# A change to a kernel

A Trainium2 kernel in Tile. Each change is traced through the code before it is run; then its result is given, and at the end why.

## The inputs

From the reference program:

~~~python
D_MODEL = 1024
BATCH = 1
SEQ = 512
DEPTH = 2
GRID_W = 64
CTX_LEN = 256
N_HEADS = 8
N_KV_HEADS = 2
HEAD_DIM = 64
Q_GROUP = N_HEADS // N_KV_HEADS
WINDOW = 128
ATTN_BLOCK = 128
ROPE_THETA = 10000.0
D_SSM = D_MODEL // 2
SSM_GROUP = 16
N_SSM_GROUPS = D_SSM // SSM_GROUP
SSM_STATE = 64
N_EXPERT_GROUPS = 4
EXPERTS_PER_GROUP = 8
N_EXPERTS = N_EXPERT_GROUPS * EXPERTS_PER_GROUP
TOP_K = 2
D_EXPERT = D_MODEL // 2
MOE_BLOCK = 128
Q_W = N_HEADS * HEAD_DIM
KV_W = N_KV_HEADS * HEAD_DIM
D_IN = Q_W + 2 * KV_W + D_SSM + 2 * D_MODEL
EPS = 1e-6
NEG_INF = -1e30
F32 = jnp.float32
kernel_name = 'hybrid_s5_swa_hmoe_prefix'
_drawn_inputs = setup_inputs
def setup_inputs(seed: int = 0) -> dict:
    key = jax.random.key(seed)
    ks = iter(jax.random.split(key, 40))
    nrm = lambda shape: jax.random.normal(next(ks), shape, F32)
    L2 = (DEPTH, 2, N_SSM_GROUPS)
    return {
        'x': nrm((BATCH, SEQ, D_MODEL)),
        'c': nrm((BATCH, D_MODEL)),
        'ctx': nrm((BATCH, CTX_LEN, D_MODEL)),
        'c_ctx': nrm((D_MODEL,)),
        'w_mod': nrm((DEPTH, D_MODEL, 6 * D_MODEL)) * (0.5 * D_MODEL ** -0.5),
        'b_mod': nrm((DEPTH, 6 * D_MODEL)) * 0.01,
        'g_norm1': 1.0 + 0.01 * nrm((DEPTH, D_MODEL)),
        'g_norm2': 1.0 + 0.01 * nrm((DEPTH, D_MODEL)),
        'w_in': nrm((DEPTH, D_MODEL, D_IN)) * D_MODEL ** -0.5,
        'attn_sink': 0.1 * nrm((DEPTH, N_HEADS)),
        'ssm_lam_re': -0.5 + 0.01 * nrm(L2 + (SSM_STATE,)),
        'ssm_lam_im': jnp.pi * jnp.arange(SSM_STATE, dtype=F32) + 0.01 * nrm(L2 + (SSM_STATE,)),
        'ssm_log_dt': jax.random.uniform(next(ks), L2, F32, minval=math.log(1e-3), maxval=math.log(1e-1)),
        'ssm_b_re': nrm(L2 + (SSM_STATE, SSM_GROUP)) * (2 * SSM_GROUP) ** -0.5,
        'ssm_b_im': nrm(L2 + (SSM_STATE, SSM_GROUP)) * (2 * SSM_GROUP) ** -0.5,
        'ssm_c_re': nrm(L2 + (SSM_GROUP, SSM_STATE)) * SSM_STATE ** -0.5,
        'ssm_c_im': nrm(L2 + (SSM_GROUP, SSM_STATE)) * SSM_STATE ** -0.5,
        'ssm_d': nrm((DEPTH, D_SSM)),
        'w_glu': nrm((DEPTH, D_SSM, D_SSM)) * D_SSM ** -0.5,
        'w_br_attn': nrm((DEPTH, Q_W, D_MODEL)) * Q_W ** -0.5,
        'w_br_ssm': nrm((DEPTH, D_SSM, D_MODEL)) * D_SSM ** -0.5,
        'w_out': nrm((DEPTH, D_MODEL, D_MODEL)) * D_MODEL ** -0.5,
        'w_router_group': nrm((DEPTH, D_MODEL, N_EXPERT_GROUPS)) * D_MODEL ** -0.5,
        'w_router_expert': nrm((DEPTH, D_MODEL, N_EXPERTS)) * D_MODEL ** -0.5,
        'w_exp_gate': nrm((DEPTH, N_EXPERTS, D_MODEL, D_EXPERT)) * D_MODEL ** -0.5,
        'w_exp_up': nrm((DEPTH, N_EXPERTS, D_MODEL, D_EXPERT)) * D_MODEL ** -0.5,
        'w_exp_down': nrm((DEPTH, N_EXPERTS, D_EXPERT, D_MODEL)) * D_EXPERT ** -0.5,
        'g_final': 1.0 + 0.01 * nrm((D_MODEL,)),
    }
def setup_inputs(seed=0):
    import zlib
    import numpy as np
    out = dict(_drawn_inputs(seed))
    spreads = {}
    factors = {'b_mod': 3.569,
     'g_norm1': 8.0,
     'g_norm2': 4.457,
     'attn_sink': 8.0,
     'ssm_lam_re': 8.0,
     'ssm_lam_im': 3.062,
     'ssm_log_dt': 3.433,
     'ssm_b_re': 3.676,
     'ssm_b_im': 3.594,
     'ssm_c_re': 3.769,
     'ssm_c_im': 4.125,
     'g_final': 6.238}
    for name, (base, spread) in spreads.items():
        noise = np.random.default_rng([zlib.crc32(name.encode()), seed]).standard_normal(out[name].shape)
        drawn = base * np.exp(spread * noise) if base else spread * noise
        out[name] = __import__('jax').numpy.asarray(drawn.astype(out[name].dtype))
    for name, factor in factors.items():
        out[name] = (out[name] * factor).astype(out[name].dtype)
    return out
~~~

## The kernel

This version passes the check below. Parts that the changes do not touch are left out, as marked.

~~~python
import math
from contextlib import ExitStack
import concourse.bass as bass
import concourse.tile as tile
from concourse import mybir
from concourse.bass import ds
F32 = mybir.dt.float32
F32R = mybir.dt.float32r
BF = mybir.dt.bfloat16
I32 = mybir.dt.int32
AF = mybir.ActivationFunctionType
OP = mybir.AluOpType
AX = mybir.AxisListType
ET = mybir.EngineType
D = 1024
S_LAT = 512
S_CTX = 256
NT = 6
DEPTH = 2
DIN = 3328
E_N = 32
DE = 512
CAP = 64
NB_MAX = 24
TWO_PI = 2.0 * math.pi
MAGIC = 12582912.0
EPS = 1e-6
C_ID = 0
C_J = 128
C_M01 = 256
C_EM = 384
C_EA = 401
C_R8 = 418
C_I64 = 426
C_EB = 490
C_TOK = 522
C_I24 = 528
C_ID16 = 552
C_K = 568
C_LT = 568
C_MP = 696
C_MN = 824
C_N = 952
O_U, O_K, O_V, O_Q, O_GS, O_GA = 0, 512, 640, 768, 1280, 2304
# ... lines 45 to 76 left out
def rope_table(np):
    f = 10000.0 ** (-np.arange(16, dtype=np.float64) / 16)
    t = np.arange(S_LAT)
    o = np.zeros((2, 2, 2, 2, 16, S_LAT), np.float32)
    for rc, pos in enumerate((t // 64, t % 64)):
        a = f[:, None] * pos[None, :]
        o[0, :, rc, :] = np.cos(a)
        o[1, :, rc, 0] = -np.sin(a)
        o[1, :, rc, 1] = np.sin(a)
    return o.reshape(2, 128, S_LAT).transpose(1, 0, 2)
def dap(ap, off, dims):
    return bass.AP(tensor=ap.tensor, offset=ap.offset + off, ap=[list(x) for x in dims])
N_MAIN, N_MT, N_MW, N_TEMP, N_LOW, N_PRE, N_FB = 24, 8, 6, 8, 7, 3, 4
def weave(*lists):
    items = []
    for n, lst in enumerate(lists):
        for i, f in enumerate(lst):
            items.append(((i + 0.5) / len(lst), n, i, f))
    for _, _, _, f in sorted(items, key=lambda t: t[:3]):
        f()
class K:
    def __init__(self, es, tc, d, dbg=None):
        self.tc, self.nc, self.d = tc, tc.nc, d
        self.dbg = dbg or {}
        self.flip = 0
        ent = es.enter_context
        self.const = ent(tc.tile_pool(name="const", bufs=1))
        self.main = ent(tc.tile_pool(name="main", bufs=1))
        self.temp = ent(tc.tile_pool(name="temp", bufs=N_TEMP))
        self.low = ent(tc.tile_pool(name="low", bufs=N_LOW))
        self.sm = ent(tc.tile_pool(name="sm", bufs=1))
        self.dram = ent(tc.tile_pool(name="scr", bufs=1, space=bass.MemoryType.DRAM))
        self.psum = ent(tc.tile_pool(name="ps", bufs=1, space=bass.MemoryType.PSUM))
    def m4(self, shape, name, dt=F32):
        return self.main.tile(shape, dt, tag="m4", name=name, bufs=N_MAIN)
    def mt(self, shape, name, dt=F32):
        return self.main.tile(shape, dt, tag="mt", name=name, bufs=N_MT)
    def mw(self, shape, name, dt=F32):
        return self.main.tile(shape, dt, tag="mw", name=name, bufs=N_MW)
    def t4(self, shape, name, dt=F32):
        return self.temp.tile(shape, dt, tag="t4", name=name)
    def s2k(self, shape, name, dt=F32):
        return self.low.tile(shape, dt, tag="s2k", name=name)
    def b1(self, name):
        return self.psum.tile([128, 512], F32, tag="b1", name=name, bufs=2)
    def a1(self, name):
        return self.psum.tile([128, 512], F32, tag="a1", name=name, bufs=2)
    def s2(self, name):
        return self.psum.tile([128, 1024], F32, tag="s2", name=name, bufs=2)
    def dma(self, out, in_):
        return self.nc.sync.dma_start(out, in_)
    def st(self, out, in_):
        return self.nc.scalar.dma_start(out, in_)
    def copy(self, out, in_):
        self.flip ^= 1
        if self.flip:
            return self.nc.vector.tensor_copy(out, in_)
        return self.nc.scalar.activation(out, in_, AF.Copy)
    def tap(self, name, ap):
        if name in self.dbg:
            self.nc.sync.dma_start(self.dbg[name], ap)
    def split(self, x, hi, lo, eng=None, scale=1.0):
        self.nc.scalar.activation(hi, x, AF.Copy, scale=scale)
        if scale != 1.0:
            self.nc.vector.scalar_tensor_tensor(lo, x, scale, hi.bitcast(F32), op0=OP.mult, op1=OP.subtract)
        else:
            (eng or self.nc.gpsimd).tensor_sub(lo, x, hi.bitcast(F32))
    def w3(self, src, shape, name, eng=None):
        raw = self.mw(shape, name)
        self.dma(raw, src)
        hi = self.mw(shape, name + "h", F32R)
        lo = self.mw(shape, name + "l", F32R)
        self.split(raw, hi, lo, eng)
        return hi, lo
    def w3h(self, src, name, eng=None):
        raw = self.s2k([128, 4, 128], name)
        self.dma(raw, src)
        w = self.mw([128, 2, 4, 128], name + "s", F32R)
        self.split(raw, w[:, 0], w[:, 1], eng)
        return w[:, 0], w[:, 1]
    def mm3(self, ps, w, x, start, stop):
        (wh, wl), (xh, xl) = w, x
        mm = self.nc.tensor.matmul
        mm(ps, wh, xh, start=start, stop=False)
        mm(ps, wh, xl, start=False, stop=False)
        mm(ps, wl, xh, start=False, stop=stop)
    def setup(self):
        nc, d = self.nc, self.d
        self.cT = self.const.tile([128, 8, 2], F32, name="cT")
        self.dma(self.cT, d["cc"])
        self.c = self.const.tile([128, C_K], F32, name="ctab")
        self.dma(self.c, d["const"][:, :C_K])
        c2 = self.s2k([128, C_N - C_K], "ctab2")
        self.dma(c2, d["const"][:, C_K:])
        self.ident = self.c[:, C_ID:C_ID + 128]
        self.bfc = self.const.tile([128, 4, 128], BF, name="bfc")
        nc.vector.tensor_copy(self.bfc[:, 0], self.ident)
        for i, o in ((1, C_MP), (2, C_MN), (3, C_LT)):
            nc.vector.tensor_copy(self.bfc[:, i], c2[:, o - C_K:o - C_K + 128])
        self.onesb = self.const.tile([128, 128], BF, name="onesb")
        nc.vector.memset(self.onesb, 1.0)
        self.cst = self.const.tile([128, 2], F32, name="cst")
        nc.vector.memset(self.cst[:, 0:1], EPS)
        nc.vector.memset(self.cst[:, 1:2], math.pi / 2)
        cs = self.const.tile([128, 8, 2], F32, name="cs")
        nc.scalar.activation(cs, self.cT, AF.Silu)
        self.ccT = self.const.tile([128, 8, 32], F32, name="ccT")
        nc.vector.tensor_copy(self.ccT.rearrange("p k (a r) -> p k a r", r=2),
                              cs[:, :, None, :].to_broadcast([128, 8, 16, 2]))
        self.ybuf = self.dram.tile([(E_N + NB_MAX) * CAP, D], F32, name="ybuf")
        self.xm = [self.dram.tile([NT * 128, D], F32, name=f"xm{l}") for l in range(DEPTH)]
        self.xo = self.dram.tile([NT * 128, D], F32, name="xo")
    def clear_overflow(self):
        z = self.t4([128, D], "zero")
        self.nc.vector.memset(z, 0.0)
        o = self.ybuf[E_N * CAP:].rearrange("(p a) d -> p a d", p=128)
        self.dma(o, z[:, None, :].to_broadcast([128, NB_MAX * CAP // 128, D]))
    def mod(self, l):
        nc, d = self.nc, self.d
        w = d["w_mod"][l].rearrange("(p k) n -> p k n", k=8)
        md = self.dram.tile([2, 6144], F32, name=f"md{l}")
        rounds = []
        for i in range(3):
            st = {}
            def part(kk, i=i, st=st):
                if kk == 0:
                    st["ps"] = self.s2("psmod")
                for k in (2 * kk, 2 * kk + 1):
                    wt = []
                    for q in range(2):
                        t = self.mw([128, 2, 512], "wm")
                        self.dma(t, w[:, k, (i * 4 + q * 2) * 512:(i * 4 + q * 2 + 2) * 512].rearrange("p (a n) -> p a n", a=2))
                        wt.append(t)
                    for q in range(4):
                        nc.tensor.matmul(st["ps"][32 * q:32 * q + 32, :512], self.ccT[:, k, :], wt[q // 2][:, q % 2],
                                         start=(k == 0), stop=(k == 7))
            p0 = 64 if i == 0 else 0
            def begin(i=i, st=st, p0=p0):
                st["b"] = self.s2k([128, 512], "brow")
                for q in range(4):
                    self.dma(st["b"][32 * q:32 * q + 32],
                             dap(d["b_mod"], l * 6144 + (i * 4 + q) * 512, [[0, 32], [1, 512]]))
                if i != 1:
                    st["g"] = self.s2k([128, 512], "grow")
                    for q in range(2):
                        self.dma(st["g"][p0 + 32 * q:p0 + 32 * q + 32],
                                 dap(d["g_norm1" if i == 0 else "g_norm2"], l * D + q * 512, [[0, 32], [1, 512]]))
            def end(i=i, st=st, p0=p0):
                if "b" not in st:
                    begin(i, st, p0)
                brow, gr = st["b"], st.get("g")
                row = self.s2k([128, 512], "modrow")
                nc.vector.tensor_add(row, st["ps"][:, :512], brow)
                if i != 1:
                    nc.vector.scalar_tensor_tensor(row[p0:p0 + 64], row[p0:p0 + 64], 1.0, gr[p0:p0 + 64],
                                                   op0=OP.add, op1=OP.mult)
                for q in range(4):
                    self.st(dap(md, (i * 4 + q) * 512, [[6144, 2], [1, 512]]), row[32 * q:32 * q + 2])
            rounds.append(([begin] if l == 0 and i == 0 else []) + [lambda kk=kk, part=part: part(kk) for kk in range(4)] + [end])
        return rounds, md
    def vload(self, t, md, r, v, act=False):
        (self.st if act else self.dma)(t, dap(md, r * 6144 + v * D, [[0, 128], [1, D]]))
        return t
    def vrow(self, md, r, v, name, al=None, act=False):
        return self.vload((al or self.m4)([128, D], name), md, r, v, act)
    def rstd(self, xt, st=None):
        nc = self.nc
        st = st if st is not None else self.sm.tile([128, 2], F32, tag="rstd", name="rstd", bufs=4)
        junk = self.s2k([128, D], "junk", BF)
        nc.scalar.activation(junk, xt, AF.Square, accum_out=st[:, 0:1])
        nc.scalar.activation(st[:, 1:2], st[:, 0:1], AF.Sqrt, scale=1.0 / D, bias=self.cst[:, 0:1])
        nc.vector.reciprocal(st[:, 1:2], st[:, 1:2])
        return st[:, 1:2]
    def norm_mod(self, xt, out, G, SH, rs=None, eng=None):
        nc = self.nc
        nc.vector.scalar_tensor_tensor(out, xt, self.rstd(xt) if rs is None else rs, G, op0=OP.mult, op1=OP.mult)
        (eng or nc.vector).tensor_add(out, out, SH)
    def alloc_hT(self):
        self.hl = [[self.m4([128, 2, 512], "hTl" + "hl"[i], F32R) for _ in range(4)] for i in range(2)]
        self.hc = [[self.m4([128, 4, 256], "hTc" + "hl"[i], F32R) for _ in range(2)] for i in range(2)]
# ... lines 257 to 276 left out
    def xl(self, k):
        return self.hl[0][k // 2][:, k % 2], self.hl[1][k // 2][:, k % 2]
    def xc(self, k):
        return self.hc[0][k // 4][:, k % 4], self.hc[1][k // 4][:, k % 4]
    def win(self, l, c0, name, eng=None):
        return self.w3(self.d["w_in"][l].rearrange("(k p) n -> p k n", p=128)[:, :, c0:c0 + 128], [128, 8, 128], name,
                       eng=eng)
    def gemm(self, w, lat=True, ctx=True, name="pg"):
        wh, wl = w
        pl = pc = None
        if lat:
            pl = self.b1(name + "l")
            for k in range(8):
                self.mm3(pl, (wh[:, k], wl[:, k]), self.xl(k), k == 0, k == 7)
        if ctx:
            pc = self.b1(name + "c")
            for k in range(8):
                self.mm3(pc[:, :256], (wh[:, k], wl[:, k]), self.xc(k), k == 0, k == 7)
        return pl, pc
    def u_tile(self, l, m):
        nc = self.nc
        pl, pc = self.gemm(self.win(l, O_U + m * 128, "wu"), name="pu")
        ut = self.t4([128, 8, 128], "ut")
        nc.vector.tensor_copy(ut[:, :, 32:96], pl.rearrange("p (c s) -> p s c", s=8))
        cv = pc[:, :256].rearrange("p (c s) -> p s c", s=8)
        nc.scalar.activation(ut[:, :, 0:32], cv, AF.Copy)
        nc.scalar.activation(ut[:, :, 96:128], cv, AF.Copy)
        for s in range(8):
            self.st(dap(self.ud, s * 16 * 4096 + m * 8 * 128, [[128, 8], [4096, 16], [1, 128]]), ut[:, s])
    def rope(self, out, ps):
        nc = self.nc
        raw = self.s2k([128, 512], "rraw")
        nc.scalar.activation(raw, ps, AF.Copy)
        sw = self.s2k([128, 512], "rsw")
        nc.vector.stream_shuffle(sw, raw, [(i + 16) % 32 for i in range(32)])
        nc.gpsimd.tensor_mul(sw, sw, self.rt[:, 1])
        nc.vector.tensor_mul(out, ps, self.rt[:, 0])
        nc.vector.tensor_add(out, out, sw)
    def k_tile(self, l):
        pl, pc = self.gemm(self.win(l, O_K, "wk"), name="pk")
        self.kT = self.m4([128, 768], "kT")
        self.copy(self.kT[:, :256], pc[:, :256])
        self.rope(self.kT[:, 256:], pl)
    def v_tile(self, l):
        nc = self.nc
        pl, pc = self.gemm(self.win(l, O_V, "wv"), name="pv")
        vT = self.t4([128, 768], "vT")
        self.copy(vT[:, :256], pc[:, :256])
        self.copy(vT[:, 256:], pl)
        self.v = self.m4([128, NT, 128], "v")
        for t0, n in ((0, 2), (2, 4)):
            ps = self.a1("pvt")
            for t in range(n):
                nc.tensor.transpose(ps[:, t * 128:t * 128 + 128], vT[:, (t0 + t) * 128:(t0 + t + 1) * 128], self.ident)
            self.copy(self.v[:, t0:t0 + n], ps[:, :n * 128].rearrange("p (t e) -> p t e", t=n))
    def q_tile(self, l, g, ctx_out):
        if g % 2 == 0:
            self.ql.append(self.m4([128, 2, 512], "qTl"))
        pl, pc = self.gemm(self.win(l, O_Q + g * 128, "wq"), ctx=ctx_out, name="pq")
        if ctx_out:
            self.copy(self.qc[:, g], pc[:, :256])
        self.rope(self.ql[g // 2][:, g % 2], pl)
    def attn_prep(self, l, ctx_out):
        nc = self.nc
        sink = self.sm.tile([128, 8], F32, tag="sink", name="sink")
        self.dma(sink, dap(self.d["attn_sink"], l * 8, [[0, 128], [1, 8]]))
        self.nsink = self.sm.tile([128, 8], F32, tag="nsink", name="nsink")
        nc.vector.tensor_scalar(self.nsink, sink, -1.0, None, op0=OP.mult)
    def attn_alloc(self, ctx_out):
        self.al = [self.m4([128, 2, 512], "al") for _ in range(2)]
        self.ac = self.m4([128, 4, 256], "ac") if ctx_out else None
    def attn_part(self, T, gh):
# ... lines 349 to 351 left out
        if n >= 0:
            keys += [2 + b for b in range(max(n - 1, 0), min(n + 1, 3) + 1)]
        ncol = len(keys) * 128
        runs = []
        i = 0
        while i < len(keys):
            j = i
            while j + 1 < len(keys) and keys[j + 1] == keys[j] + 1 and (j + 1) % 4 != 0:
                j += 1
            runs.append((i, j))
            i = j + 1
        masks = []
        if n > 0:
            masks.append((keys.index(2 + n - 1), 1))
        if 0 <= n < 3:
            masks.append((keys.index(2 + n + 1), 2))
        st = self.sm.tile([128, 5, 2, 2], F32, tag="ast", name="ast", bufs=2)
        P = {}
        for g in range(2):
# ... lines 371 to 374 left out
            for (i, j) in runs:
                for kv in range(2):
                    lo = kv * 64
                    nc.tensor.matmul(ps[kv][:, i * 128:(j + 1) * 128], q[lo:lo + 64],
                                     self.kT[lo:lo + 64, keys[i] * 128:(keys[j] + 1) * 128],
                                     start=(i // 4 not in seen), stop=True, skip_group_check=True)
                seen.add(i // 4)
            for kv in range(2):
                for (i, mk) in masks:
                    nc.tensor.matmul(ps[kv][:, i * 128:(i + 1) * 128], self.bfc[:, 0], self.bfc[:, mk],
                                     start=False, stop=True, skip_group_check=True)
            for kv in range(2):
                hh = kv * 4 + hg
                nc.vector.tensor_reduce(st[:, 0, kv, g:g + 1], ps[kv][:, :ncol], axis=AX.X, op=OP.max, negate=True)
                nc.vector.tensor_scalar(st[:, 1, kv, g:g + 1], st[:, 0, kv, g:g + 1], 0.125, self.nsink[:, hh:hh + 1],
                                        op0=OP.mult, op1=OP.min)
# ... lines 391 to 402 left out
        for i, kt in enumerate(keys):
# ... lines 404 to 408 left out
            PT = self.s2k([128, 512], "PT")
            self.copy(PT, pt)
            for kv in range(2):
                lo = kv * 64
                nc.tensor.matmul(po[lo:lo + 64, :256], self.v[:, kt, lo:lo + 64], PT[:, kv * 256:kv * 256 + 256],
                                 start=(i == 0), stop=(i == len(keys) - 1))
        pv = po[:, :256].rearrange("p (g q) -> p g q", g=2)
        if n >= 0:
# ... lines 417 to 419 left out
    def ssm_prep(self, l, par=None):
        nc, d = self.nc, self.d
        V = nc.vector
# ... lines 423 to 425 left out
        def t32(name):
            used.append(name)
            return tab[:, len(used) - 1]
        if par is None:
            par = sm.tile([128, 3, 32], F32, tag="spar", name="spar")
            self.dma(par, d["lam"][l])
        lr, li, ldt = par[:, 0], par[:, 1], par[:, 2]
        Cx = self.m4([128, 2, 32, 16], "sC")
        Bt = self.m4([128, 2, 32, 16], "sB")
# ... lines 435 to 452 left out
        e1, ex, p, msk = t32("se1"), t32("sex"), t32("sp"), sm.tile([128, 32], mybir.dt.uint32, tag="smsk", name="smsk")
# ... lines 454 to 494 left out
        keep = sm.tile([128, 2, 32], F32, tag="skeep", name="skeep")
# ... lines 496 to 519 left out
        dd = sm.tile([128, 8], F32, tag="sdd", name="sdd")
        self.dma(dd, d["ssd"][l])
        kd = self.dram.tile([32, 16, 240], F32, name=f"kd{l}")
        yd = self.dram.tile([128, 32 * 96], F32, name=f"yd{l}")
        kf = self.dram.tile([128, 4096], F32, name=f"kf{l}")
# ... lines 525 to 528 left out
        def P(ri):
            return pw[:, ri, g0:g0 + 4, o:o + 8, None].to_broadcast(sh)
        def M(ri):
            return BC[r][:, ri, g0:g0 + 4, None, :].to_broadcast(sh)
# ... lines 533 to 541 left out
    def ssm_W(self, s, b, E):
        W = self.mt([128, 2, 4, 8, 16], "sW")
        self.outer(s, W, b * 4, 0, 1, False, E)
        s["W"][b] = W
    def ssm_mats(self, l, s, b):
        nc = self.nc
        V, G = nc.vector, nc.gpsimd
        g0 = b * 4
        UD = self.m4([128, 2, 4, 128], "UD")
        self.dma(UD[:, 0], dap(self.ud, b * 512, [[4096, 128], [1, 512]]))
        Kf = self.s2k([128, 4, 128], "Kf")
        self.dma(Kf, dap(s["kf"], b * 512, [[4096, 128], [1, 512]]))
        self.ssm_W(s, b, G)
        rot = self.mt([128, 2, 4, 128], "srot")
        a = self.s2k([128, 4, 128], "ra")
        G.tensor_mul(a, s["tau"][:, g0:g0 + 4, None].to_broadcast([128, 4, 128]),
                     self.c[:, None, C_J:C_J + 128].to_broadcast([128, 4, 128]))
        V.tensor_scalar(UD[:, 1], a, MAGIC, MAGIC, op0=OP.add, op1=OP.subtract)
        V.tensor_sub(a, a, UD[:, 1])
        nc.scalar.activation(rot[:, 1], a, AF.Sin, scale=TWO_PI)
        V.scalar_tensor_tensor(a, a, -1.0, a, op0=OP.mult, op1=OP.max)
        nc.scalar.activation(rot[:, 0], a, AF.Sin, scale=-TWO_PI, bias=self.cst[:, 1:2])
        G.tensor_mul(UD[:, 1], s["rho"][:, g0:g0 + 4, None].to_broadcast([128, 4, 128]),
                     self.c[:, None, C_M01:C_M01 + 128].to_broadcast([128, 4, 128]))
        CA = self.mt([128, 2, 4, 8, 16], "sCA")
        self.outer(s, CA, g0, 8, 0, True, V)
        s["mats"][b] = dict(CA=CA, rot=rot, U=UD[:, 0], D0=UD[:, 1], Kf=Kf)
    def ssm_win(self, s, b):
        nc = self.nc
        W = s["W"].pop(b)
        Win = self.mt([128, 2, 4, 128], "sWin")
        for ri in range(2):
            pt = self.a1("pWt")
            for g in range(4):
                nc.tensor.transpose(pt[:, g * 128:g * 128 + 128], W[:, ri, g].rearrange("p s m -> p (s m)"), self.ident)
            self.copy(Win[:, ri], pt.rearrange("p (g c) -> p g c", g=4))
        s["mats"][b]["Win"] = Win
    def ssm_kern(self, l, s, c):
        nc = self.nc
        V = nc.vector
        g0 = c * 8
        BCf = s["BC"][0].rearrange("p r g m -> p (r g m)")
        pk = [self.a1("pKf"), self.a1("pKr")]
        for dr in range(2):
            r0 = dr * 64
            for gq in range(2):
                W = s["W"][2 * c + gq]
                for q in range(4):
                    g = g0 + gq * 4 + q
                    for ri in range(2):
                        o = (ri * 32 + g) * 16
                        n = min(32, 1024 - o)
                        nc.tensor.matmul(pk[dr][32 * q:32 * q + n, gq * 128:gq * 128 + 128],
                                         BCf[r0:r0 + 64, o:o + n], W[r0:r0 + 64, ri, q].rearrange("p s m -> p (s m)"),
                                         start=(ri == 0), stop=(ri == 1), skip_group_check=True)
        del s["W"][2 * c], s["W"][2 * c + 1]
        Kt = self.s2k([128, 2, 15, 16], "Kt")
        kf = pk[0][:, :256].rearrange("p (a s m) -> p a s m", a=2, s=8)
        kr = pk[1][:, :256].rearrange("p (a s m) -> p a s m", a=2, s=8)
        V.tensor_copy(Kt[:, :, 0:7], kf[:, :, 0:7])
        nc.scalar.activation(Kt[:, :, 8:15], kr[:, :, 1:8], AF.Copy)
        tk = self.sm.tile([128, 2, 16], F32, tag="tk", name="tk")
        V.tensor_mul(tk, self.c[:, None, C_ID16:C_ID16 + 16].to_broadcast([128, 2, 16]),
                     s["dd"][:, c * 2:c * 2 + 2, None].to_broadcast([128, 2, 16]))
        V.tensor_add(tk, tk, kf[:, :, 7])
        V.tensor_add(Kt[:, :, 7], tk, kr[:, :, 0])
        kd = s["kd"]
        for q in range(4):
            self.st(dap(kd, (g0 + q) * 3840, [[240, 16], [4 * 3840, 2], [1, 240]]),
                    Kt[32 * q:32 * q + 16].rearrange("p a s m -> p a (s m)"))
    def ssm_kern2(self, l, s, c):
        nc = self.nc
        g0 = c * 8
        kd = s["kd"]
        KT = self.t4([128, 8, 128], "KT")
        for t in range(8):
            self.dma(KT[t * 16:t * 16 + 16], dap(kd, g0 * 3840 + (7 - t) * 16, [[240, 16], [3840, 8], [1, 128]]))
        Kf = self.t4([128, 8, 128], "Kfs")
        for hf in range(2):
            pt = self.a1("pKt")
            for g in range(4):
                nc.tensor.transpose(pt[:, g * 128:g * 128 + 128], KT[:, hf * 4 + g], self.ident)
            self.copy(Kf[:, hf * 4:hf * 4 + 4], pt.rearrange("p (g c) -> p g c", g=4))
        self.st(dap(s["kf"], g0 * 128, [[4096, 128], [1, 1024]]), Kf.rearrange("p g c -> p (g c)"))
    def ssm_pre(self, l, par=None):
        s = {}
        out = [lambda: s.update(self.ssm_prep(l, par))]
        for c in range(4):
            out.append(lambda c=c: self.ssm_W(s, 2 * c, self.nc.vector))
            out.append(lambda c=c: self.ssm_W(s, 2 * c + 1, self.nc.gpsimd))
            out.append(lambda c=c: self.ssm_kern(l, s, c))
            if c:
                out.append(lambda c=c: self.ssm_kern2(l, s, c - 1))
        out.append(lambda: self.ssm_kern2(l, s, 3))
        return s, out
    def ssm_in(self, l, s, b, ctx_out):
        nc = self.nc
        V, G = nc.vector, nc.gpsimd
        ncol = 96 if ctx_out else 64
        m = s["mats"][b]
        U = m["U"]
        pv = self.s2("pV")
        for g in range(4):
            for ri in range(2):
                nc.tensor.matmul(pv[:, ri * 512 + g * 128:ri * 512 + g * 128 + 128], m["Win"][:, ri, g], U[:, g],
                                 start=True, stop=True)
        pvv = pv.rearrange("p (r c) -> p r c", r=2)
        def rt(ri):
            return m["rot"][:, ri].rearrange("p g c -> p (g c)")
        T1 = self.t4([128, 2, 512], "T1")
        T2 = self.t4([128, 2, 512], "T2")
        V.tensor_mul(T1, pvv, rt(0)[:, None, :].to_broadcast([128, 2, 512]))
        V.tensor_mul(T2, pvv, rt(1)[:, None, :].to_broadcast([128, 2, 512]))
        V.tensor_add(T1[:, 0], T1[:, 0], T2[:, 1])
        V.tensor_sub(T1[:, 1], T1[:, 1], T2[:, 0])
        Z = T1
        ZS = self.t4([128, 2, 512], "ZS")
        Df = m["D0"].rearrange("p g c -> p (g c)")
        for ri in range(2):
            V.tensor_tensor_scan(ZS[0:64, ri, 1:512], Df[0:64, 0:511], Z[0:64, ri, 0:511], 0.0,
                                 op0=OP.mult, op1=OP.add)
            V.tensor_tensor_scan(ZS[64:128, ri, 0:511][:, ::-1], Df[64:128, 1:512][:, ::-1],
                                 Z[64:128, ri, 1:512][:, ::-1], 0.0, op0=OP.mult, op1=OP.add)
        zv = ZS.rearrange("p r (g c) -> p r g c", g=4)
        G.memset(zv[0:64, :, :, 96:97], 0.0)
        G.memset(zv[64:128, :, :, 127:128], 0.0)
        zc = zv[:, :, :, 32:32 + ncol]
        def rx(ri):
            return m["rot"][:, None, ri, :, 32:32 + ncol].to_broadcast([128, 2, 4, ncol])
        X1 = self.t4([128, 2, 4, ncol], "X1")
        X2 = self.t4([128, 2, 4, ncol], "X2")
        V.tensor_mul(X1, zc, rx(0))
        V.tensor_mul(X2, zc, rx(1))
        V.tensor_sub(X1[:, 0], X1[:, 0], X2[:, 1])
        V.tensor_add(X1[:, 1], X1[:, 1], X2[:, 0])
        m["X"] = X1
    def ssm_out(self, l, s, b, ctx_out):
        nc = self.nc
        ncol = 96 if ctx_out else 64
        m = s["mats"][b]
        Kf = m["Kf"]
        X, U, CA = m["X"], m["U"], m["CA"]
        py = self.a1("py")
        for g in range(4):
            o = py[:, g * ncol:(g + 1) * ncol]
            nc.tensor.matmul(o, Kf[:, g], U[:, g, 32:32 + ncol], start=True, stop=False)
            nc.tensor.matmul(o, CA[:, 0, g].rearrange("p s m -> p (s m)"), X[:, 0, g], start=False, stop=False)
            nc.tensor.matmul(o, CA[:, 1, g].rearrange("p s m -> p (s m)"), X[:, 1, g], start=False, stop=True)
        Y = self.s2k([128, 4, ncol], "sY")
        nc.scalar.activation(Y, py[:, :4 * ncol].rearrange("p (g c) -> p g c", g=4), AF.Gelu_apprx_tanh)
        yd = s["yd"]
        self.st(dap(yd, b * 4 * 96, [[32 * 96, 128], [96, 4], [1, ncol]]), Y)
        del s["mats"][b]
    def z_split(self, s, ctx_out):
# ... lines 696 to 700 left out
        for k in range(4):
# ... lines 702 to 705 left out
            if ctx_out:
                parts.append((z[:, :, 64:96], s["zc"][0][:, k], s["zc"][1][:, k]))
            for src, hi, lo in parts:
                self.split(src.rearrange("p t c -> p c t"), hi.rearrange("p (c t) -> p c t", t=8),
                           lo.rearrange("p (c t) -> p c t", t=8))
    def glu_tile(self, l, s, m, ctx_out):
# ... lines 712 to 716 left out
        wh, wl = self.w3h(self.d["w_glu"][l].rearrange("(k p) n -> p k n", p=128)[:, :, m * 128:m * 128 + 128], "wglu")
        todo = [(512, lambda k: (s["zl"][0][k // 2][:, k % 2], s["zl"][1][k // 2][:, k % 2]),
                 self.sr[m // 2][:, m % 2])]
        if ctx_out:
            todo.append((256, lambda k: (s["zc"][0][:, k], s["zc"][1][:, k]), self.src[:, m]))
        for n, x, dst in todo:
            ps = self.b1("pglu")
# ... lines 724 to 730 left out
    def halves(self, xl, xc, name, scale):
        out = []
        for x in list(xl) + ([xc] if xc is not None else []):
            hi, lo = self.mt(list(x.shape), name + "h", F32R), self.mt(list(x.shape), name + "l", F32R)
            self.split(x, hi, lo, self.nc.vector, scale)
            out.append((hi, lo))
        return out
    def gate_tile(self, l, m, which, ctx_out, eng=None):
        nc = self.nc
        pl, pc = self.gemm(self.win(l, (O_GS, O_GA)[which] + m * 128, "wg", eng), True, ctx_out, name="pg")
        for ps, n, o in ((pl, 512, 0), (pc, 256, 512)):
            if ps is not None:
                g = self.s2k([128, 512], "gs")
                nc.scalar.activation(g[:, :n], ps[:, :n], AF.Tanh, scale=0.5)
                self.st(self.gd[which][m, :, o:o + n], g[:, :n])
    def br_tile(self, l, m, which, x, ctx_out, eng=None):
# ... lines 747 to 750 left out
        bh, bl = self.w3h(d[("w_br_ssm", "w_br_attn")[which]][l].rearrange("(k p) n -> p k n", p=128)
                          [:, :, m * 128:m * 128 + 128], "wbr", eng)
        todo = [(512, 0, lambda k: (x[k // 2][0][:, k % 2], x[k // 2][1][:, k % 2]), self.ml[m // 2][:, m % 2])]
        if ctx_out:
            todo.append((256, 512, lambda k: (x[2][0][:, k], x[2][1][:, k]), self.mc[m // 4][:, m % 4]))
        for n, o, st, dst in todo:
            g = dst if which == 0 else self.s2k([128, 512], "gate")[:, :n]
# ... lines 758 to 764 left out
    def merged_split(self, T):
        hi, lo = self.mw([128, 8, 128], "mlh", F32R), self.mw([128, 8, 128], "mll", F32R)
        if T < 2:
            src = [(self.mc[i][:, :, T * 128:T * 128 + 128], 4) for i in range(2)]
        else:
            src = [(self.ml[i][:, :, (T - 2) * 128:(T - 1) * 128], 2) for i in range(4)]
        k = 0
        for x, n in src:
            self.split(x, hi[:, k:k + n], lo[:, k:k + n], self.nc.vector, 0.5)
            k += n
        return hi, lo
    def load_wo(self, l, k):
        src = self.d["w_out"][l].rearrange("(k p) n -> p k n", p=128)
        hi, lo = self.m4([128, D], "woh", F32R), self.m4([128, D], "wol", F32R)
        for n in range(2):
            cs = slice(n * 512, n * 512 + 512)
            raw = self.s2k([128, 512], "wor")
            self.dma(raw, src[:, k, cs])
            self.split(raw, hi[:, cs], lo[:, cs], self.nc.vector if k % 2 else None)
        return hi, lo
# ... lines 785 to 815 left out
    def route(self, l, lg, nt):
        nc = self.nc
        V = nc.vector
        sm = self.sm
        work = []
        def carve(n):
            if not work or work[-1][1] + n > 1024:
                work.append([self.t4([128, 1024], "rwork"), 0])
            t, o = work[-1]
            work[-1][1] = o + n
            return t[:, o:o + n]
        def tl(name, w):
            n = nt
            for x in w:
                n *= x
            a = carve(n)
            if len(w) == 1:
                return a.rearrange("p (t a) -> p t a", t=nt)
            return a.rearrange("p (t a b) -> p t a b", t=nt, a=w[0])
        L = lg[:, :nt]
        gl, le = L[:, :, 0:4], L[:, :, 4:36]
        r8 = self.c[:, C_R8:C_R8 + 8]
        def first_max(vals, n, name):
            mx = tl(name + "m", [1])
            V.tensor_reduce(mx, vals, axis=AX.X, op=OP.max)
            eq = tl(name + "e", [n])
            V.tensor_tensor(eq, vals, mx.to_broadcast([128, nt, n]), op=OP.is_equal)
            V.tensor_mul(eq, eq, r8[:, None, :n].to_broadcast([128, nt, n]))
            mk = tl(name + "k", [1])
            V.tensor_reduce(mk, eq, axis=AX.X, op=OP.max)
            oh = tl(name + "o", [n])
            V.tensor_tensor(oh, eq, mk.to_broadcast([128, nt, n]), op=OP.is_equal)
            return mx, oh
# ... lines 849 to 868 left out
        w = sm.tile([128, nt, 2], F32, tag="rw", name="rw")
# ... lines 870 to 874 left out
        OH = carve(2 * nt * 32).rearrange("p (k t e) -> p k t e", k=2, t=nt)
# ... lines 876 to 879 left out
        A = sm.tile([128, nt, 32], BF, tag="rA", name="rA")
# ... lines 881 to 883 left out
        Af = A.rearrange("p t e -> p (t e)")
        nc.tensor.matmul(pc[:, :n32], self.bfc[:, 3], Af, start=True, stop=True, skip_group_check=True)
        nc.tensor.matmul(pc[:, 256:256 + n32], self.onesb, Af, start=True, stop=True, skip_group_check=True)
        tot = tl("rtot", [32])
        V.tensor_copy(tot, pc[:, 256:256 + n32].rearrange("p (t e) -> p t e", e=32))
# ... lines 889 to 908 left out
        q = sm.tile([128, 3, 2, nt], F32, tag="rq", name="rq")
# ... lines 910 to 915 left out
        ov = sm.tile([128, 2, nt], F32, tag="rov", name="rov")
# ... lines 917 to 919 left out
        slot = sm.tile([128, 2, nt], F32, tag="rslot", name="rslot")
        V.tensor_add(slot, ov, q[:, 0])
        sloti = sm.tile([128, 2, nt], I32, tag="rsloti", name="rsloti")
        V.tensor_copy(sloti, slot)
        pi = self.b1("pidx")
        for k in range(2):
            for t in range(nt):
                R = sm.tile([128, 64], F32, tag="rR", name="rR", bufs=2)
                V.tensor_scalar(R, self.c[:, C_I64:C_I64 + 64], q[:, 0, k, t:t + 1], None, op0=OP.is_equal)
                TK = sm.tile([128, 32], F32, tag="rTK", name="rTK", bufs=2)
# ... lines 930 to 934 left out
        idx = sm.tile([128, 16], I32, tag="ridx", name="ridx")
# ... lines 936 to 939 left out
        bef = sm.tile([1, NB_MAX + 1], F32, tag="rbef", name="rbef")
# ... lines 941 to 943 left out
        befi = sm.tile([1, NB_MAX + 1], I32, tag="rbefi", name="rbefi")
        V.tensor_copy(befi, bef)
        return dict(w=w, slot=slot, sloti=sloti, idx=idx, befi=befi)
    def expert_w(self, l, e):
        d = self.d
        out = []
        for nm, per in (("w_exp_gate", 2), ("w_exp_up", 2), ("w_exp_down", 1)):
            w = d[nm][l][ds(e, 1)].rearrange("a (k p) f -> p (a k) f", p=128)
            lst = []
            for i in range(4):
                al = self.m4 if per == 2 and i < 3 or per == 1 and i < 2 else self.mt if per == 2 else self.mw
                t = al([128, per, 1024 // per], "xw")
                self.dma(t, w[:, i * per:(i + 1) * per])
                lst.append(t)
            out.append(lst)
        return out
    def expert(self, W, xT, col, yout):
# ... lines 961 to 963 left out
        for k in range(8):
            for i, ws in enumerate((wg, wu)):
                for hf in range(2):
                    nc.tensor.matmul(pg[hf * 64:hf * 64 + 64, i * 256:i * 256 + 256], xT[:, k, col:col + 64],
                                     ws[k // 2][:, k % 2, hf * 256:hf * 256 + 256],
                                     start=(k == 0 and i == 0), stop=(k == 7), skip_group_check=True)
        sg = self.s2k([128, 256], "esg")
        nc.scalar.activation(sg, pg[:, :256], AF.Silu)
# ... lines 972 to 978 left out
        py = self.b1("pye")
# ... lines 980 to 987 left out
    def moe(self, l, h2d, rt, nt, pre, between, late):
        nc = self.nc
        ybuf = self.ybuf
        W = dict(pre)
        for pr in range(16):
# ... lines 993 to 1009 left out
            for i in range(2):
                e = pr * 2 + i
                self.expert(W.pop(e), xT, i * 64, ybuf[e * CAP:(e + 1) * CAP])
            if pr:
                for f in between[(pr - 1) * len(between) // 13:pr * len(between) // 13]:
                    f()
        self.overflow(l, h2d, rt, nt)
    def overflow(self, l, h2d, rt, nt):
        nc, tc = self.nc, self.tc
        ybuf = self.ybuf
        ctr = self.sm.tile([128, 1], F32, tag="octr", name="octr")
        nc.vector.memset(ctr, float(E_N * CAP))
        nblk = nc.values_load(rt["befi"][0:1, NB_MAX:NB_MAX + 1], min_val=0, max_val=NB_MAX)
        with tc.For_i(0, nblk, 1) as ib:
            ev = nc.values_load(rt["befi"][0:1, ds(ib, 1)], engines=(ET.SP,), min_val=0, max_val=E_N - 1)
            W = self.expert_w(l, ev)
            rel = self.sm.tile([128, 2, nt], F32, tag="orel", name="orel")
# ... lines 1027 to 1029 left out
            for k in range(2):
                for t in range(nt):
                    R = self.sm.tile([128, 64], F32, tag="rR", name="oR", bufs=2)
# ... lines 1033 to 1035 left out
            oi = self.sm.tile([64, 1], I32, tag="oidx", name="oidx")
# ... lines 1037 to 1047 left out
    def gather_tile(self, i, rt, al):
        ya = []
        for k in range(2):
            y = al([128, D], "ya")
            self.nc.gpsimd.indirect_dma_start(out=y, out_offset=None, in_=self.ybuf,
                                              in_offset=bass.IndirectOffsetOnAxis(ap=rt["sloti"][:, k, i:i + 1], axis=0))
            ya.append(y)
        return ya
    def combine_tile(self, i, T, xt, ya, rt, gt2):
        nc = self.nc
        nc.scalar.activation(ya[0], ya[0], AF.Copy, scale=rt["w"][:, i, 0:1])
        nc.vector.scalar_tensor_tensor(ya[0], ya[1], rt["w"][:, i, 1:2], ya[0], op0=OP.mult, op1=OP.add)
        nc.vector.tensor_mul(ya[0], ya[0], gt2[T < 2])
        nc.gpsimd.tensor_add(xt, xt, ya[0])
    def xin(self, l, T):
        if l:
            return self.xo[T * 128:T * 128 + 128]
        if T < 2:
            return self.d["ctx"][T * 128:T * 128 + 128]
        return self.d["x"][(T - 2) * 128:(T - 1) * 128]
    def mixer(self, l, s, fill3):
        ctx_out = l < DEPTH - 1
        self.gd = [self.dram.tile([8, 128, 768], F32, name=f"gd{l}_{i}") for i in range(2)]
        self.rt = self.m4([128, 2, 512], "rtab")
        self.dma(self.rt, self.d["rope"])
        self.attn_prep(l, ctx_out)
        self.ql = []
        if ctx_out:
            self.qc = self.m4([128, 4, 256], "qTc")
        dense = [lambda: self.k_tile(l), lambda: self.v_tile(l)]
        dense += [lambda g=g: self.q_tile(l, g, ctx_out) for g in range(4)]
        dense += [lambda m=m: self.gate_tile(l, m, 0, ctx_out) for m in range(8)]
        nf = len(fill3) * N_FB // 5
        ssm = []
        for b in range(8):
            ssm.append(lambda b=b: self.ssm_in(l, s, b, ctx_out))
            if b < 7:
                ssm.append(lambda b=b: self.ssm_mats(l, s, b + 1))
                ssm.append(lambda b=b: self.ssm_win(s, b + 1))
            ssm.append(lambda b=b: self.ssm_out(l, s, b, ctx_out))
        self.ssm_mats(l, s, 0)
        self.ssm_win(s, 0)
        weave(ssm, dense, fill3[:nf])
        att = [lambda: self.attn_alloc(ctx_out)]
        att += [lambda T=T, gh=gh: self.attn_part(T, gh)
                for T in ([0, 1] if ctx_out else []) + [2, 3, 4, 5] for gh in range(2)]
        h = {}
        def half(w):
            h[w] = self.halves(*((self.sr, self.src if ctx_out else None) if w == 0 else (self.al, self.ac)), "sa"[w], (0.5, 1.0)[w])
        dense = [lambda: self.z_split(s, ctx_out)] + [lambda m=m: self.glu_tile(l, s, m, ctx_out) for m in range(4)]
        dense += [lambda: half(0)] + [lambda m=m: self.br_tile(l, m, 0, h[0], ctx_out) for m in range(8)]
        dense += [lambda m=m: self.gate_tile(l, m, 1, ctx_out, self.nc.vector if m % 2 else None) for m in range(8)]
        if l == 0:
            dense.insert(6, self.clear_overflow)
        weave(att, dense)
        half(1)
        self.wo = []
        weave([lambda m=m: self.br_tile(l, m, 1, h[1], ctx_out, self.nc.vector) for m in range(8)], fill3[nf:],
              [lambda k=k: self.wo.append(self.load_wo(l, k)) for k in range(8)])
    def run(self):
        nc, d = self.nc, self.d
        self.setup()
        par = self.sm.tile([128, 3, 32], F32, tag="spar", name="spar")
        self.dma(par, d["lam"][0])
        r0, md = self.mod(0)
        for f in r0[0]:
            f()
        order = [2, 3, 4, 5, 0, 1]
        xs = {T: self.m4([128, D], "x0") for T in order}
        for T in order[:2]:
            self.dma(xs[T], self.xin(0, T))
        rows = {c: (self.vrow(md, int(c), 1, "G1", self.mt, True), self.vrow(md, int(c), 0, "SH1", self.mt, True))
                for c in (False, True)}
        for T in order[2:]:
            self.st(xs[T], self.xin(0, T))
        s, pre = self.ssm_pre(0, par)
        pre.pop(0)()
        rs = self.sm.tile([128, NT, 36], F32, tag="lg", name="rs6")
        rs = {T: self.rstd(xs[T], rs[:, T, 0:2]) for T in order}
        self.alloc_hT()
        for T in order:
            self.norm1_tile(T, xs[T], rows, rs[T], eng=nc.gpsimd if T % 2 else None)
        for l in range(DEPTH):
            last = l == DEPTH - 1
            tiles = [2, 3, 4, 5] if last else [2, 3, 4, 5, 0, 1]
            nt = len(tiles)
            fill = []
            if not last:
                fill = r0[1] + r0[2]
                r1, md1 = self.mod(1)
                for r in r1:
                    fill += r
            self.ud = self.dram.tile([128, 4096], F32, name=f"ud{l}")
            us = [lambda m=m: self.u_tile(l, m) for m in range(4)]
            if l == 0:
                weave(us, pre)
            else:
                weave(us)
            self.mixer(l, s, fill)
            self.tap(f"mg{l}", self.ml[0])
            self.wr = self.sm.tile([128, 8, 36], F32, tag="wr", name="wr")
            self.dma(self.wr, d["w_rt"][l].rearrange("(k p) n -> p k n", p=128))
            h2d = self.dram.tile([nt * 128, D], F32, name=f"h2d{l}")
            lg = self.sm.tile([128, NT, 36], F32, tag="lg", name="lg")
            for i, T in enumerate(tiles):
                if i in (0, 4):
                    rows = tuple(self.vrow(md, int(T < 2), v, f"row{v}") for v in (2, 4, 3))
                self.out_tile(l, i, T, rows, lg, h2d, lambda T, l=l: self.xin(l, T))
            early = {e: self.expert_w(l, e) for e in range(N_PRE)}
            rt = self.route(l, lg, nt)
            self.tap(f"idx{l}", rt["idx"])
            s1, pre = (None, []) if last else self.ssm_pre(1)
            wh = {}
            def late0(l=l, last=last, md=md, md1=None if last else md1, wh=wh):
                al = self.m4
                wh["gt2"] = {c: self.mt([128, D], "gt2") for c in ((True, False) if not last else (False,))}
                if last:
                    wh["gf"] = al([128, D], "gf")
                else:
                    wh["rows"] = {c: (al([128, D], "G1"), al([128, D], "SH1")) for c in (True, False)}
                wh["x"] = [al([128, D], "xc") for _ in range(4)]
            def late1(l=l, last=last, md=md, md1=None if last else md1, wh=wh, tiles=tiles):
                for c, t in wh["gt2"].items():
                    self.vload(t, md, int(c), 5)
                for i in range(4):
                    self.dma(wh["x"][i], self.xm[l][tiles[i] * 128:tiles[i] * 128 + 128])
                if last:
                    self.dma(wh["gf"], dap(d["g_final"], 0, [[0, 128], [1, D]]))
                else:
                    for c, (g, sh) in wh["rows"].items():
                        self.vload(g, md1, int(c), 1)
                        self.vload(sh, md1, int(c), 0)
            self.moe(l, h2d, rt, nt, early, pre, (late0, late1))
            for T in tiles[4:]:
                xt = self.mt([128, D], "xc")
                self.dma(xt, self.xm[l][T * 128:T * 128 + 128])
                wh["x"].append(xt)
            ya = [self.gather_tile(i, rt, self.t4 if i < 4 else self.mw) for i in range(nt)]
            if not last:
# ... lines 1187 to 1199 left out
def kernel_body(tc, d, dbg=None, layers=DEPTH):
    with ExitStack() as es:
        K(es, tc, d, dbg).run()
def prepare(inputs):
    import numpy as np
    a = {n: np.asarray(v) for n, v in inputs.items()}
    o = {}
# ... lines 1207 to 1219 left out
    def gp(t):
        return t.transpose(0, 1, 3, 2).reshape(DEPTH, 128, 32)
    ldt = np.broadcast_to(a["ssm_log_dt"][:, :, None, :], (DEPTH, 2, 64, 32)).reshape(DEPTH, 128, 32)
    o["lam"] = np.stack([gp(a["ssm_lam_re"]), gp(a["ssm_lam_im"]), ldt], axis=2)
    bs = [a[n].transpose(0, 1, 3, 2, 4).reshape(DEPTH, 128, 32, 16) for n in ("ssm_b_re", "ssm_b_im")]
    cs = [a[n].transpose(0, 1, 4, 2, 3).reshape(DEPTH, 128, 32, 16) for n in ("ssm_c_re", "ssm_c_im")]
    o["bc"] = np.stack(cs + bs, axis=2)
    dm = a["ssm_d"].reshape(DEPTH, 8, 4, 16)
    o["ssd"] = np.concatenate([dm, dm], axis=3).transpose(0, 2, 3, 1).reshape(DEPTH, 128, 8)
    return {n: np.ascontiguousarray(v) for n, v in o.items()}
def kernel(**inputs):
    import concourse.bacc as _bacc
    import concourse.tile as _tile
    from concourse import mybir as _mybir
    from concourse.bass_utils import run_bass_kernel_spmd as _run
    nc = _bacc.Bacc("TRN2", target_bir_lowering=False, num_devices=1)
    arrays, d = {}, {}
    for name, a in prepare(inputs).items():
        arrays[f"in_{name}_dram"] = a
        d[name] = nc.dram_tensor(f"in_{name}_dram", a.shape, _mybir.dt.from_np(a.dtype), kind="ExternalInput").ap()
    d["out"] = nc.dram_tensor("out_0_dram", (S_LAT, D), F32, kind="ExternalOutput").ap()
    with _tile.TileContext(nc) as tc:
        kernel_body(tc, d)
    r = _run(nc, [arrays], core_ids=[0])
    return r.results[0]["out_0_dram"].reshape(1, S_LAT, D)
~~~

## The check

Each version is built for the chip and then run in the instruction-level simulator with its race detector on. The run must end, and the outputs must be finite and agree with the reference within bounds. A version can fail by a data race, a semaphore race, a deadlock, NaN or inf, wrong values, a read of memory that it has not written, or a refusal by the build. The simulator fills memory that was never written with NaN and refuses most reads of bytes that still belong to an earlier tile. Tile gives a tile its slot at its first write; tiles of one tag take their slots in the order in which the code first writes them, while other ready work may be reordered; a deadlock over slots is found when the kernel is built.

## Change 1, to the kernel above

~~~diff
--- before.py
+++ after.py
@@ -630,9 +630,7 @@
             out.append(lambda c=c: self.ssm_W(s, 2 * c, self.nc.vector))
             out.append(lambda c=c: self.ssm_W(s, 2 * c + 1, self.nc.gpsimd))
             out.append(lambda c=c: self.ssm_kern(l, s, c))
-            if c:
-                out.append(lambda c=c: self.ssm_kern2(l, s, c - 1))
-        out.append(lambda: self.ssm_kern2(l, s, 3))
+            out.append(lambda c=c: self.ssm_kern2(l, s, c))
         return s, out
     def ssm_in(self, l, s, b, ctx_out):
         nc = self.nc
@@ -1065,7 +1063,7 @@
         if T < 2:
             return self.d["ctx"][T * 128:T * 128 + 128]
         return self.d["x"][(T - 2) * 128:(T - 1) * 128]
-    def mixer(self, l, s, fill3):
+    def mixer(self, l, s, fill3, kern):
         ctx_out = l < DEPTH - 1
         self.gd = [self.dram.tile([8, 128, 768], F32, name=f"gd{l}_{i}") for i in range(2)]
         self.rt = self.m4([128, 2, 512], "rtab")
@@ -1081,6 +1079,8 @@
         ssm = []
         for b in range(8):
             ssm.append(lambda b=b: self.ssm_in(l, s, b, ctx_out))
+            if b % 2 == 0:
+                ssm += kern[b * 2:b * 2 + 4]
             if b < 7:
                 ssm.append(lambda b=b: self.ssm_mats(l, s, b + 1))
                 ssm.append(lambda b=b: self.ssm_win(s, b + 1))
@@ -1109,6 +1109,8 @@
         self.setup()
         par = self.sm.tile([128, 3, 32], F32, tag="spar", name="spar")
         self.dma(par, d["lam"][0])
+        s, pre = self.ssm_pre(0, par)
+        pre.pop(0)()
         r0, md = self.mod(0)
         for f in r0[0]:
             f()
@@ -1120,8 +1122,6 @@
                 for c in (False, True)}
         for T in order[2:]:
             self.st(xs[T], self.xin(0, T))
-        s, pre = self.ssm_pre(0, par)
-        pre.pop(0)()
         rs = self.sm.tile([128, NT, 36], F32, tag="lg", name="rs6")
         rs = {T: self.rstd(xs[T], rs[:, T, 0:2]) for T in order}
         self.alloc_hT()
@@ -1140,10 +1140,11 @@
             self.ud = self.dram.tile([128, 4096], F32, name=f"ud{l}")
             us = [lambda m=m: self.u_tile(l, m) for m in range(4)]
             if l == 0:
-                weave(us, pre)
+                weave(us, pre[:4])
+                pre = pre[4:]
             else:
                 weave(us)
-            self.mixer(l, s, fill)
+            self.mixer(l, s, fill, [] if l else pre)
             self.tap(f"mg{l}", self.ml[0])
             self.wr = self.sm.tile([128, 8, 36], F32, tag="wr", name="wr")
             self.dma(self.wr, d["w_rt"][l].rearrange("(k p) n -> p k n", p=128))
@@ -1238,7 +1239,7 @@
         arrays[f"in_{name}_dram"] = a
         d[name] = nc.dram_tensor(f"in_{name}_dram", a.shape, _mybir.dt.from_np(a.dtype), kind="ExternalInput").ap()
     d["out"] = nc.dram_tensor("out_0_dram", (S_LAT, D), F32, kind="ExternalOutput").ap()
-    with _tile.TileContext(nc) as tc:
+    with _tile.TileContext(nc, schedule_with_timeline_sim=True) as tc:
         kernel_body(tc, d)
     r = _run(nc, [arrays], core_ids=[0])
     return r.results[0]["out_0_dram"].reshape(1, S_LAT, D)
~~~

### Trace

1. Hunks in order.
 - `ssm_pre`: `kern2(c)` now directly follows `kern(c)`. DRAM `kd`, `kf`; tags `mt`, `t4`, `s2k`, `a1`.
 - `mixer` signature: new argument `kern`.
 - `mixer` list: `kern[b*2:b*2+4]` is inserted after `ssm_in` for even b.
 - `run`: `ssm_pre(0, par)` and `pre.pop(0)()` move above `self.mod(0)` and the `x0` tiles. Tags of the moved prep: `m4`, `t4`, `sm`.
 - `run`, layer loop: `weave(us, pre[:4])`, `pre = pre[4:]`, and `mixer(..., [] if l else pre)`.
 - `kernel`: `TileContext(nc, schedule_with_timeline_sim=True)`.

2. List arithmetic. `out` holds prep plus 4 entries for each of 4 values of c, 17 in all. Before it was 1 + 4*3 + 3 + 1 = 17 as well. After the pop 16 remain. `pre[:4]` is W0, W1, kern(0), kern2(0). The other 12 go to the mixer. b=0 takes 0:4 (c=1), b=2 takes 4:8 (c=2), b=4 takes 8:12 (c=3), and b=6 takes 12:16, which is empty. Every entry runs exactly once.

3. Does every reader of `kf` come after its writer? `ssm_kern2(c)` writes columns c*1024 to c*1024+1023. `ssm_mats(b)` reads `dap(s["kf"], b * 512, ...)`, 512 columns, so it needs c = b//2. mats(0) runs before the weave, after kern2(0) in `weave(us, pre[:4])`. In slot b=0 the order is in(0), c=1 group, mats(1), which needs c=0. In slot 1, mats(2) needs c=1, already written. In slot 3, mats(4) needs c=2, written in slot 2. In slot 5, mats(6) needs c=3, written in slot 4; mats(7) needs the same. `weave` keeps each list's own order, since its keys rise with i. All reads follow their writes.

4. Is the `kd` round trip ordered, now that it is immediate? `kern` stores through `self.st` (scalar queue) and `kern2` loads through `self.dma` (sync queue). The Trainium skill's DMA page says that two DMAs are not ordered by queue or engine, so a completion wait is required. Both accesses go through `dap`, which keeps `ap.tensor` of the same DRAM tile and gives the real range, so the dependency is recorded and its semaphore generated. No wait was hand-written and none is removed. kern2(c) reads from (7-t)*16 in each group's 240 values: t=0 gives 112..239 and t=7 gives 0..127. Those lie in the full 240-value row written for 8 groups: q steps 3840, a steps 4*3840. No unwritten byte is read.

5. Can the `s["W"]` keys collide? kern c=1 uses keys 2 and 3 and, after its matmuls, runs `del s["W"][2 * c], s["W"][2 * c + 1]`. mats(1) then sets key 1 and `ssm_win` pops it. mats(2) sets key 2 only after kern(1) has deleted it. In slot 4, keys 6 and 7 are made and deleted; mats(5) makes 5, and mats(6) makes 6 in slot 5. At mats(0), key 0 was already deleted by kern(0). No collision.

6. Tag `mt` in the mixer, 8 slots. Before slot 0: rot0, CA0 and Win0, with W0 released by its transposes. The inserted pair W2, W3 makes 5. If kern(1) lags, W1, rot1 and CA1 make 8, and Win1 has to wait. What frees a slot? rot0 and Win0 end with ssm_in(0), earlier in code; W2 and W3 end with kern(1), also earlier. None of these depends on Win1. CA0 alone waits for ssm_out(0), which comes after. The same counts hold at b=2 and b=4. No cycle.

7. Tag `t4`, 8 slots. After ssm_in(b) only X1 lives on, until ssm_out(b). kern2 takes KT and Kfs: 3 held. The `vT` tile in `dense` is used up within its function. Tag `s2k`, 7 slots: Kf(b) lives until ssm_out(b), Kf(b+1) joins it, Kt and `ra` are short. The mod `end` rows are local to one call here, because `begin` is separate only for l=0, i=0. Room remains.

8. PSUM. kern takes both `a1` slots, pKf and pKr, and fully reads them before its function ends. kern2, `ssm_win`, `v_tile` and `ssm_out` each take `a1` within one call. `psmod` is held across calls but sits in `s2`, which the inserted calls never use. Could an open accumulation group lose its bits? The PSUM page says a start clears the bank times the written quadrants. In kern each region's ri=0, ri=1 pair finishes before the next start in that quadrant, and each tile has its own bank, so no pending sum is destroyed. For g=31, ri=1, n is 16, yet ri=0 writes 32 rows, so all rows of the region are written.

9. Operands in the mixer. `ssm_W` for odd tiles uses gpsimd on SBUF tables only; kern uses vector and scalar for PSUM reads. `dd` must survive until kern(3): its `sdd` tag is next written by layer 1's prep, in code after the mixer, so that write waits for the last reader. `s["BC"]` was already needed by `ssm_mats(7)`. The body of `outer` is left out.

10. The moved prep. The printed parts read `par`, loaded just above, and write new m4 tiles. Its constants (`self.c`, `self.cst`) come from `self.setup()`, which stays first. Nothing printed reads `md`, `xs`, `rows` or `hT`. Most of `ssm_prep` is left out and is not judged. Slots in `m4`: 6 `x0` tiles and 12 hT tiles coexist as before with the same prep tiles; only their order changes. Prep now takes slots first, and its temporary tiles need nothing from the later ones. `brow` and `grow` are now first written after prep.

11. Layer 1's list in `moe`. `between` still has 17 entries over 13 steps, cut at 1,2,3,5,6,7,9,10,11,13,14,15,17. Index 1 is W0, 2 is W1, and 3,4 are kern(0) and kern2(0); the last cuts are W6, W7, then 15,16. Both tiles of a W pair are again held together across at most one whole pair of experts. Three prefetched experts hold 2 `mt` tiles each, 6, plus 2 for W, is 8. A later load waits on an earlier expert's release, not on a later kern alone. The W6, W7 release moves from step 12 to 13, where only the last experts remain. The exact place of prefetch and late calls is left out.

12. The mixer for l=1 receives `[]`, whose slices are empty, and its `s` was filled entirely in `moe`.

13. The new `TileContext` argument selects how scheduling is timed. A different order of ready work still obeys the recorded dependencies and the slot order. The Trainium skill does not say more about it, so no fault can be rested on it.

14. Weighing: no printed line yields a certain fault. The riskiest new access is the read of `kf` by `ssm_mats(2)`, `(4)` and `(6)` inside the weave; it is closed by `ssm += kern[b * 2:b * 2 + 4]`, which puts each group's write one slot earlier in the same ordered list. Remaining doubt lies in slot pressure in `moe` and in the scheduler option. The forecast is that the version passes.

Verdict before the run: it passes the check (chance of passing: 83 in 100).

### Result

The version passed the check.

## Why change 1 passed

A near version produced NaN or inf:

~~~text
NonfiniteError: kf0_187 has 65536 nan elements, 100%
~~~

From that version to this one:

~~~diff
--- before.py
+++ after.py
@@ -1080,10 +1080,10 @@
         for b in range(8):
             ssm.append(lambda b=b: self.ssm_in(l, s, b, ctx_out))
+            if b % 2 == 0:
+                ssm += kern[b * 2:b * 2 + 4]
             if b < 7:
                 ssm.append(lambda b=b: self.ssm_mats(l, s, b + 1))
                 ssm.append(lambda b=b: self.ssm_win(s, b + 1))
             ssm.append(lambda b=b: self.ssm_out(l, s, b, ctx_out))
-            if kern:
-                ssm += kern[b * len(kern) // 4:(b + 1) * len(kern) // 4]
         self.ssm_mats(l, s, 0)
         self.ssm_win(s, 0)
~~~

The easiest break is the read of `kf` in `ssm_mats`: `dap(s["kf"], b * 512, [[4096, 128], [1, 512]])`. Its columns for b=2 and b=3 are written only by `ssm_kern2(1)`. In this version `ssm += kern[b * 2:b * 2 + 4]` puts W2, W3, kern(1) and kern2(1) in slot 0, before `ssm_mats(2)` in slot 1. Groups 2 and 3 follow in slots 2 and 4, before `ssm_mats(4)` and `ssm_mats(6)` in slots 3 and 5.

The near version cut the 12 entries into threes, placed after `ssm_out`. Slot 0 got W2, W3 and kern(1); kern2(1) came only after `ssm_out(1)`, while `ssm_mats(2)` stands earlier in slot 1. That load reads 128 × 512 = 65536 elements, all unwritten, which fits "65536 nan elements, 100%". The message does not name b, so b=2 is likely; by the code it is the only early read, since groups 2 and 3 are complete after slots 2 and 3.

The deciding rule follows from the code and the simulator's NaN fill: Tile orders a read after writes earlier in the code, and cannot supply a write that the code issues later.

The trace in hindsight. Step 3 decided it, with step 2's slices: each `kern2` precedes the first `ssm_mats` that reads its columns. Step 14 names the same line as the guard, and the near run confirms that risk.

The cuts in step 11 recount correctly, with `kern(3)` at index 15 in step 13.

Steps 10 and 11 leave `ssm_prep` and parts of `moe` unjudged because their lines are left out, and step 13 rests on a guess about the scheduler option. The pass settles these doubts for the build and the simulator: slot pressure gave no deadlock, and `schedule_with_timeline_sim=True` was accepted. Chip behaviour: not run.

To carry over. When producer closures are sliced into another ordered list through a DRAM scratch tile, write out the slices with numbers and check that each column range's store is issued before its first load, since Tile does not make a load wait for a write that comes later in the code.
